# A change to a kernel

A Trainium2 kernel in Tile. Each change is traced through the code before it is run; then its result is given, and at the end why.

## The inputs

From the reference program:

~~~python
D_MODEL = 1024
BATCH = 1
SEQ = 256
DEPTH = 1
GRID_W = 64
CTX_LEN = 256
D_FOURIER = 512
F_GROUPS = 4
F_GROUP_DIM = D_FOURIER // F_GROUPS
D_RNN = 1024
RNN_HEADS = 8
RNN_BLOCK = D_RNN // RNN_HEADS
CONV_W = 4
CONV_LEFT = 2
LRU_C = 8.0
COL_R0 = D_FOURIER
COL_G0 = COL_R0 + D_RNN
COL_M0 = COL_G0 + D_RNN
D_IN = COL_M0 + 2 * D_MODEL
N_EXPERTS = 32
TOP_K = 4
D_EXPERT = 1024
SWIGLU_ALPHA = 1.702
SWIGLU_LIMIT = 7.0
MOE_BLOCK = 256
EPS = 1e-6
kernel_name = "hybrid_fnet_rglru_moe_dit_block"
_drawn_inputs = setup_inputs
def setup_inputs(seed: int = 0) -> dict:
    key = jax.random.key(seed)
    ks = jax.random.split(key, 32)
    f32 = jnp.float32
    nrm = lambda k, s, sc: jax.random.normal(k, s, f32) * sc
    u = jax.random.uniform(ks[16], (DEPTH, 2, D_RNN), f32, 0.9, 0.999)
    a0 = u ** (1.0 / LRU_C)
    lru_lambda = jnp.log(a0) - jnp.log1p(-a0)
    return {
        "x": nrm(ks[0], (BATCH, SEQ, D_MODEL), 1.0),
        "c": nrm(ks[1], (BATCH, D_MODEL), 1.0),
        "ctx": nrm(ks[2], (BATCH, CTX_LEN, D_MODEL), 1.0),
        "c_ctx": nrm(ks[3], (D_MODEL,), 1.0),
        "w_ada": nrm(ks[4], (DEPTH, D_MODEL, 6 * D_MODEL), 0.5 * D_MODEL ** -0.5),
        "b_ada": nrm(ks[5], (DEPTH, 6 * D_MODEL), 0.01),
        "norm1": 1.0 + nrm(ks[6], (DEPTH, D_MODEL), 0.02),
        "w_in": nrm(ks[7], (DEPTH, D_MODEL, D_IN), D_MODEL ** -0.5),
        "conv_w": nrm(ks[8], (DEPTH, CONV_W, D_RNN), CONV_W ** -0.5),
        "conv_b": nrm(ks[9], (DEPTH, D_RNN), 0.01),
        "gate_a_w": nrm(ks[10], (DEPTH, 2, RNN_HEADS, RNN_BLOCK, RNN_BLOCK), RNN_BLOCK ** -0.5),
        "gate_a_b": nrm(ks[11], (DEPTH, 2, D_RNN), 0.01),
        "gate_x_w": nrm(ks[12], (DEPTH, 2, RNN_HEADS, RNN_BLOCK, RNN_BLOCK), RNN_BLOCK ** -0.5),
        "gate_x_b": nrm(ks[13], (DEPTH, 2, D_RNN), 0.01),
        "lru_lambda": lru_lambda,
        "w_fourier": nrm(ks[14], (DEPTH, D_FOURIER, D_MODEL), D_FOURIER ** -0.5),
        "w_rnn": nrm(ks[15], (DEPTH, D_RNN, D_MODEL), D_RNN ** -0.5),
        "w_out": nrm(ks[17], (DEPTH, D_MODEL, D_MODEL), D_MODEL ** -0.5),
        "norm2": 1.0 + nrm(ks[18], (DEPTH, D_MODEL), 0.02),
        "w_router": nrm(ks[19], (DEPTH, D_MODEL, N_EXPERTS), D_MODEL ** -0.5),
        "b_router": nrm(ks[20], (DEPTH, N_EXPERTS), 0.01),
        "w_gu": nrm(ks[21], (DEPTH, N_EXPERTS, D_MODEL, 2 * D_EXPERT), D_MODEL ** -0.5),
        "b_gu": nrm(ks[22], (DEPTH, N_EXPERTS, 2 * D_EXPERT), 0.01),
        "w_down": nrm(ks[23], (DEPTH, N_EXPERTS, D_EXPERT, D_MODEL), D_EXPERT ** -0.5),
        "b_down": nrm(ks[24], (DEPTH, N_EXPERTS, D_MODEL), 0.01),
        "norm_f": 1.0 + nrm(ks[25], (D_MODEL,), 0.02),
    }
def setup_inputs(seed=0):
    import zlib
    import numpy as np
    out = dict(_drawn_inputs(seed))
    spreads = {}
    factors = {'norm1': 5.685,
     'conv_b': 3.313,
     'gate_a_b': 42.756,
     'gate_x_b': 33.135,
     'norm2': 13.02,
     'b_router': 31.158,
     'b_gu': 46.303,
     'b_down': 193.925,
     'norm_f': 22.294}
    for name, (base, spread) in spreads.items():
        noise = np.random.default_rng([zlib.crc32(name.encode()), seed]).standard_normal(out[name].shape)
        drawn = base * np.exp(spread * noise) if base else spread * noise
        out[name] = __import__('jax').numpy.asarray(drawn.astype(out[name].dtype))
    for name, factor in factors.items():
        out[name] = (out[name] * factor).astype(out[name].dtype)
    return out
~~~

## The kernel

This version passes the check below. Parts that the changes do not touch are left out, as marked.

~~~python
import math
from contextlib import ExitStack
import numpy as np
import concourse.bass as bass
import concourse.tile as tile
from concourse import mybir
from concourse._compat import with_exitstack
import concourse._compat as _compat
def _quiet(msg, *args, **kwargs):
    pass
_compat.warn_once_per_call_stack = _quiet
_compat.log.warn_once_per_call_stack = _quiet
F32 = mybir.dt.float32
F32R = mybir.dt.float32r
BF = mybir.dt.bfloat16
I32 = mybir.dt.int32
U32 = mybir.dt.uint32
AF = mybir.ActivationFunctionType
OP = mybir.AluOpType
AX = mybir.AxisListType
ET = mybir.EngineType
P = 128
T = 256
D = 1024
KD = D // P
DF = 512
NE = 32
TOPK = 4
FE = 1024
CAP = 64
MORE = 32
BOTH = CAP + MORE
EPS = 1e-6
ALPHA = 1.702
LIMIT = 7.0
SLOT = 2048
NSLOT = 19
NT2K = 8
CW = 256
LAST = NE
FIRST = 2
BIG = 3e38
LA = 4
WIDTH = 6
LAG = 0.5
ROOM = 1.7
SLACK = 0.5
SPARE = 2
ORDER = "g0 G0 a g1 a R1 M0 four0 a four1 G1 G2 g2 G3 a a a g3 R2 M1 a a M2 a g4 M3 M4 a g5 R3 a M5 M6 a a a g6 a g7 M7 f0 f1 f2 a r0 f3 r1 r2 r3 o0 o1 o2 o3"
KEEP = "777777775763354513242122"
BIAS = 8
HEAD = "ada0 R0 ada1 ada2 ada3 F0 ada4 F1 ada5 ada6 ada7"
STEPS = "p0 s0 l0 R0 p1 n0 s1 l1 p2 s2 l2 F0 p3 mR01 s3 mR02 l3 p4 mF02 F1 s4 mR03 mF03 l4 p5 mR04 s5 p6 mF14 l5 s6 p7 mF05 l6 mF15 s7 mR06 mF06 l7 mF07 mF17 mR07"
SPLIT = {"R0": "APVP", "F0": "VPVP", "F1": "APVP"}
WARM = 10
HEAD_END = 54.0
STEP = {"R": 5.1, "F": 2.6, "g": 2.6, "G": 2.6, "M": 2.6, "f": 2.6, "r": 2.6, "o": 2.6, "four": 2.6, "ada": 0.9}
def order_of(text):
    n = 0
    for w in text.split():
        if w == "a":
            yield "ada", n
            n += 1
        else:
            yield w.rstrip("0123456789"), int(w[-1])
S_C, S_CC, S_N1, S_N2, S_CW, S_CB, S_GA, S_GX, S_LAM, S_END = 0, 8, 16, 24, 32, 64, 72, 88, 104, 120
C_ID, C_UT, C_IO, C_END = 0, 128, 256, 512
B_CH, B_END = 512, 768
N_C = T // 2 + 1
@with_exitstack
def block_kernel(ctx: ExitStack, tc: tile.TileContext, x, cx, small, b_ada, w_ada0, w_ada, w_in, gate_w,
                 w_f, w_r, w_o, w_rt, b_rt, w_gu, b_gu, w_dn, b_dn, nf, c_a, c_b, out):
    nc = tc.nc
    V, S, G, PE = nc.vector, nc.scalar, nc.gpsimd, nc.tensor
    per = ctx.enter_context(tc.tile_pool(name="per", bufs=1))
    tmp = ctx.enter_context(tc.tile_pool(name="tmp", bufs=1))
    rng = ctx.enter_context(tc.tile_pool(name="rng", bufs=NSLOT))
    psp = ctx.enter_context(tc.tile_pool(name="psp", bufs=8, space=bass.MemoryType.PSUM))
    ctx.enter_context(tc.manual_schedule())
    def bank():
        return psp.tile([P, 512], F32, name="bank")
    def t2k(dt=F32):
        return tmp.tile([P, 512], dt, name="t2k", bufs=NT2K)
    def extra(name, shape=(P, 8 * 67)):
        return tmp.tile(list(shape), F32, name=name)
    def square_sum(src, acc):
        junk = tmp.tile([P, src.shape[-1]], BF, name="t2k", bufs=NT2K)
        S.activation(junk, src, AF.Square, accum_out=acc)
    now = [0.0]
    tf = {"A": 0.0, "V": 0.0, "P": 0.0, "D": 0.0}
    at = {}
    def book(e, cost, after=0.0):
        tf[e] = max(tf[e], now[0], after) + cost
        return tf[e]
    def least(after=0.0, **cost):
        return min(cost, key=lambda e: max(tf[e], now[0], after) + cost[e])
    free = [NSLOT]
    held = {}
    todo = []
    def slot(name, dt=F32):
        assert free[0] > 0, name
        free[0] -= 1
        t = rng.tile([P, SLOT], dt, name="slot")
        held[name] = t
        return t
    def drop(*names):
        for name in names:
            del held[name]
            free[0] += 1
    def load(name, src, a):
        t = slot(name)
        nc.sync.dma_start(out=t.rearrange("p (a f) -> p a f", a=a) if a > 1 else t, in_=src)
        at[name] = book("D", 2.92) + 2.0
    def pump(keep=0):
        while todo and free[0] > keep:
            load(*todo.pop(0))
    def get(name, a):
        while name not in held:
            load(*todo.pop(0))
        return held[name].rearrange("p (a f) -> p a f", a=a)
    w_of = {"R": (w_in, 2), "F": (w_in, 0), "G": (w_in, 6), "M": (w_in, 10), "r": (w_r, 0), "o": (w_o, 0)}
    seq = []
    for n, c in order_of(ORDER):
        seq.extend([((n, c), j) for j in range(1 if n in ("g", "four", "ada") else 2)])
    for w in HEAD.split():
        n, c = w.rstrip("0123456789"), int(w[-1])
        if n == "ada":
            todo.append((w, w_ada0[c], 1))
        else:
            todo.append((w, w_of[n][0][w_of[n][1] + c], 1))
    for it, j in seq:
        c = it[1]
# ... lines 133 to 149 left out
    ca = per.tile([P, C_END], F32, name="ca")
    nc.sync.dma_start(out=ca, in_=c_a)
    ident = ca[:, C_ID:C_ID + P]
    before = ca[:, C_UT:C_UT + P]
    iota1 = ca[:, C_IO:C_IO + T]
    xs = per.tile([P, 2, D], F32, name="xs")
# ... lines 156 to 160 left out
    b0 = t2k()[:2 * KD, :P]
# ... lines 162 to 164 left out
    def ada_bias(g):
        b4 = t2k()[:4]
        nc.sync.dma_start(out=b4, in_=b_ada[4 * g:4 * g + 4])
        return b4
    def hilo(hi, lo, src, n, after=0.0):
        ca, cv = 0.1 + 0.00083 * n, 0.1 + 0.00052 * n
        if least(after, A=ca, V=cv) == "A":
# ... lines 172 to 177 left out
        if least(t, V=cv, P=cp + LAG) == "V":
# ... lines 179 to 182 left out
    def mm3(p, l, r, start, stop):
        PE.matmul(p, lhsT=l[0], rhs=r[0], start=start, stop=False, skip_group_check=True)
        PE.matmul(p, lhsT=l[0], rhs=r[1], start=False, stop=False, skip_group_check=True)
        PE.matmul(p, lhsT=l[1], rhs=r[0], start=False, stop=stop, skip_group_check=True)
    pt = bank()
    PE.transpose(pt[:, :S_END], sm, ident[:S_END, :S_END])
    smT = per.tile([P, S_END], F32, name="smT")
    V.tensor_copy(smT, pt[:, :S_END])
    sg = tmp.tile([P, 16], F32, name="sg")
    S.activation(sg, smT[:, S_C:S_C + 16], AF.Sigmoid)
    sil = tmp.tile([P, KD, 32], F32, name="ct")
# ... lines 194 to 196 left out
    def rstd_of(ss, n):
        v = tmp.tile([P, 4, 4], F32, name="rs", bufs=3)[:, :, :n]
        V.tensor_scalar(v[:, 0], ss, 0.25 / D, 0.25 * EPS, op0=OP.mult, op1=OP.add)
        S.activation(v[:, 1], v[:, 0], AF.Sqrt)
        V.reciprocal(v[:, 2], v[:, 1])
        for t in range(n):
            V.scalar_tensor_tensor(v[:, 3, t:t + 1], v[:, 2, t:t + 1], v[:, 0, t:t + 1], v[:, 1, t:t + 1],
                                   op0=OP.mult, op1=OP.add)
        V.reciprocal(v[:, 3], v[:, 3])
        return v[:, 3]
    lam = smT[:, S_LAM:S_END]
    sp = per.tile([P, 2, 16], F32, name="sp")
    lw = tmp.tile([P, 4, 16], F32, name="lw")
# ... lines 210 to 228 left out
    ss = tmp.tile([P, 4], F32, name="ss", bufs=2)
# ... lines 230 to 235 left out
    rs = rstd_of(ss, 4)
    def normed(o):
        for t in range(2):
            S.activation(hx[:, t, o], xs[:, t, o], AF.Copy, scale=rs[:, t:t + 1])
        for t in range(2):
            V.tensor_scalar(hc[:, t, o], hc[:, t, o], rs[:, 2 + t:3 + t], None, op0=OP.mult)
    normed(slice(0, 2 * P))
    def ada_step(p, n, k):
        w = get(f"ada{n}", 4)
        for j in range(4):
            PE.matmul(p[32 * j:32 * j + 32], lhsT=sil[:, k, :], rhs=w[:, j], start=k == 0, stop=False,
                      skip_group_check=True)
        drop(f"ada{n}")
    def ada_end(p, b4, m):
        for j in range(4):
            PE.matmul(p[32 * j:32 * j + 32], lhsT=ident[0:4, j:j + 1].to_broadcast([4, 32]), rhs=b4,
                      start=False, stop=True, skip_group_check=True)
        S.activation(m, p, AF.Copy)
        return m
    def ada_cols(m):
        p = bank()
        for c in range(4):
            PE.transpose(p[:, c * P:(c + 1) * P], m[:, c * P:(c + 1) * P], ident)
        return p.rearrange("p (c v j r) -> p c v j r", c=4, v=2, j=2)
    def ada_row(m, j, dst, scale=1.0):
        p = bank()
        PE.matmul(p, lhsT=ident[:, 32 * j:32 * j + 1].to_broadcast([P, P]), rhs=m, start=True, stop=True)
        S.activation(dst, p, AF.Copy, scale=scale)
# ... lines 264 to 274 left out
        at[it, j] = hilo(t[:, 0], t[:, 1], raw, D, at.get(key, 0.0))
# ... lines 276 to 280 left out
    def hparts(k, i, o=0, n=T):
        return [h[:, k, o:o + n] for h in hT[i]]
    def pe_R(c, ks):
        if ks[0] == 0:
            bk_of["R", c] = [bank(), bank()]
        for k in ks:
            t = sp_of[("R", c), k // 4]
            for i in range(2):
                for a in range(2):
                    mm3(bk_of["R", c][i][:, a * T:(a + 1) * T], [t[:, s, k % 4, i * P:(i + 1) * P] for s in range(2)],
                        hparts(k, a), k == 0 and a == 0, k == KD - 1)
    def pe_w(it, j, acts):
        if j == 0:
            bk_of[it] = bank()
        t = sp_of[it, j]
        for k in range(4 * j, 4 * j + 4):
            for i in range(2):
                mm3(bk_of[it][:, i * T:(i + 1) * T], [t[:, s, k % 4, i * P:(i + 1) * P] for s in range(2)], acts(k),
                    k == 0 and i == 0, k == KD - 1)
    def pe_t(it, ks, acts):
        if ks[0] == 0:
            bk_of[it] = bank()
        for k in ks:
            t = sp_of[it, k // 4]
            for i in range(2):
                mm3(bk_of[it][:, i * T:(i + 1) * T], acts(k, i), [t[:, s, k % 4] for s in range(2)],
                    k == 0 and i == 0, k == KD - 1)
    def pe_f(it, j):
        if j == 0:
            bk_of[it] = bank()
        t = sp_of[it, 0]
        for g in range(4):
            mm3(bk_of[it][:, j * T:(j + 1) * T], [t[:, s, g, j * P:(j + 1) * P] for s in range(2)],
                [yTs[:, s, g] for s in range(2)], g == 0 and j == 0, g == 3)
    def two(p):
        return p.rearrange("p (a t) -> p a t", a=2)
    Z, U, A, L, GP, PG = {}, {}, {}, {}, {}, {}
    yl = None
    def tap(j, h):
        return smT[:, S_CW + j * KD + h:S_CW + j * KD + h + 1]
    def conv_z(c):
        ub = per.tile([P, 2, 512], F32, name="row")
# ... lines 323 to 334 left out
    def conv_u(h):
        e = V
        at["u", h] = book("V", 2.7, at["z", h])
        z, u = Z.pop(h), U[h]
        e.tensor_copy(z[:, 1:4, 0:2], z[:, 0:3, 64:66])
        e.tensor_copy(z[:, 0:3, 66:67], z[:, 1:4, 2:3])
        uu = u.rearrange("p (r l) -> p r l", r=8)
        e.tensor_scalar(uu, z[:, :, 0:64], tap(0, h), smT[:, S_CB + h:S_CB + h + 1], op0=OP.mult, op1=OP.add)
        for j in (1, 2, 3):
            e.scalar_tensor_tensor(uu, z[:, :, j:j + 64], tap(j, h), uu, op0=OP.mult, op1=OP.add)
    def gate_split(h):
        gw, us = [t2k(F32R), t2k(F32R)], [t2k(F32R), t2k(F32R)]
        key = f"gates{h // 4}"
        t = hilo(gw[0], gw[1], get(key, 4)[:, h % 4], 512, at[key])
        if h % 4 == 3:
            drop(key)
        at[("g", h), 0] = max(t, hilo(us[0], us[1], U[h], 512, at["u", h]))
        GP[h] = gw, us
    def pe_gates(h):
        gw, us = GP.pop(h)
        PG[h] = []
        for d in range(2):
            for i in range(2):
                p = bank()
                o = (2 * i + d) * P
                mm3(p, [g[:, o:o + P] for g in gw], us, True, True)
                PG[h].append(p)
    def lru_gates(h):
        if h % 2 == 0:
            L["a"] = slot(f"La{h}").rearrange("p (h d t) -> p h d t", h=2, d=2)
        A[h] = L["a"][:, h % 2]
        l = L[h] = slot(f"L{h}").rearrange("p (a d t) -> p a d t", a=2, d=2)
        for d in range(2):
            for i, s0 in ((0, S_GA), (1, S_GX)):
                c = s0 + d * KD + h
                S.activation(l[:, i, d], PG[h][2 * d + i], AF.Sigmoid, bias=smT[:, c:c + 1])
                t = book("A", 0.6)
            at["t", h] = book("P", 1.25, t)
            G.tensor_mul(l[:, 1, d], l[:, 1, d], U[h])
    def lru_decay(h):
        l = L[h]
        for d in range(2):
            c = d * KD + h
            S.activation(A[h][:, d], l[:, 0, d], AF.Exp, scale=sp[:, 1, c:c + 1])
            S.activation(l[:, 0, d], l[:, 0, d], AF.Tanh, scale=sp[:, 0, c:c + 1])
            at["d", h] = book("A", 1.25)
    def lru_sqrt(c):
        for h in (2 * c, 2 * c + 1):
            S.activation(L[h][:, 0], L[h][:, 0], AF.Sqrt)
            at["s", h] = book("A", 1.6)
    def lru_scan(h, d):
        l = L[h]
        V.scalar_tensor_tensor(l[:, 0, d], A[h][:, d], 1.0, l[:, 0, d], op0=OP.add, op1=OP.mult)
        V.tensor_mul(l[:, 0, d], l[:, 0, d], l[:, 1, d])
        a, b, y = A[h][:, d], l[:, 0, d], l[:, 1, d]
        if d == 0:
            V.tensor_tensor_scan(y, a, b, 0.0, op0=OP.mult, op1=OP.add)
        else:
            V.tensor_tensor_scan(y[:, T - 1::-1], a[:, T - 1::-1], b[:, T - 1::-1], 0.0, op0=OP.mult, op1=OP.add)
            V.tensor_tensor_scan(y[:, 2 * T - 1:T - 1:-1], a[:, 2 * T - 1:T - 1:-1], b[:, 2 * T - 1:T - 1:-1],
                                 y[:, 0:1], op0=OP.mult, op1=OP.add)
        at["sc", h, d] = book("V", 2.8)
    def lru_out(h):
        nonlocal yl
        l = L[h]
        if yl is None:
            yl = slot("yl").rearrange("p (k t) -> p k t", k=KD)
        e, n, cost = (V, "V", 0.4) if least(V=0.4, P=0.8) == "V" else (G, "P", 0.8)
        at["y", h] = book(n, cost, at["sc", h, 1])
        e.tensor_add(yl[:, h], l[:, 1, 0, T:], l[:, 1, 1, T:])
        drop(f"L{h}")
        if h % 2:
            drop(f"La{h - 1}")
# ... lines 408 to 443 left out
    def merge_slot(i):
        if i not in mg:
            mg[i] = slot(f"mg{i}").rearrange("p (k t) -> p k t", k=KD)
        return mg[i]
# ... lines 448 to 450 left out
    def add(level, needs, engines, f, *args):
        units.append((level, len(at) + len(units), needs, engines, f, args))
        units.sort(key=lambda u: u[0])
    def run_unit(force=False):
        for u in units:
            if all(k in at and (force or at[k] <= now[0] + SLACK) for k in u[2]) \
                    and (force or min(tf[e] for e in u[3]) < now[0] + ROOM):
                units.remove(u)
                u[4](*u[5])
                return True
        return False
    ada_p, ada_b = {}, {}
    g1b = None
    mod2 = per.tile([P, 2, KD], F32, name="mod2")
    wrt = tmp.tile([P, KD, NE], F32, name="gw")
    ss2 = tmp.tile([P, 2, 4], F32, name="ss2")
    pl = []
    def tokens(k, t):
        return hparts(k, 1, t * P, P)
    def x_half(k):
        return hparts(k, 1)
    def pre(it, j):
        n, c = it
        if n == "g":
            gate_split(c)
        elif n in w_of or n == "f":
            split_half(it, j)
    def mid(it, j):
# ... lines 479 to 483 left out
        elif n in "GM":
# ... lines 485 to 495 left out
        elif n == "ada":
# ... lines 497 to 501 left out
            if k == KD - 1:
                m = per.tile([P, 512], F32, name="m2") if g == 2 else t2k()
# ... lines 504 to 507 left out
        elif n in w_of:
            drop(f"{n}{c}s{j}")
    def ys_part(q):
        nonlocal ysp
        if not ysp:
            ysp = [slot(f"ys{s}", F32R).rearrange("p (k t) -> p k t", k=KD) for s in range(2)]
        o = slice(4 * q, 4 * q + 4)
        e, n, cost = (V, "V", 1.2) if least(V=1.2, P=2.3) == "V" else (G, "P", 2.3)
        e.tensor_mul(gl[:, o], gl[:, o], yl[:, o])
        at["ys", q] = hilo(ysp[0][:, o], ysp[1][:, o], gl[:, o], D, book(n, cost))
        if q:
            drop("gl", "yl")
# ... lines 520 to 605 left out
    ones = per.tile([P, P], F32, name="ones")
    V.memset(ones, 1.0)
    lb = per.tile([P, NE], F32, name="lb")
    bt = per.tile([3 * NE, 2 * FE], BF, name="bt")
    sel = per.tile([3 * NE, NE], BF, name="sel")
    brt = per.tile([1, NE], F32, name="brt")
    iota0 = per.tile([P, NE], F32, name="iota0")
    V.tensor_scalar(iota0, iota1[:, :NE], -1.0, None, op0=OP.add)
    def bias_load():
        raw = slot("bias")
        at["bias"] = book("D", 2.5) + 2.0
        for g in range(3):
            nc.sync.dma_start(out=raw[g * NE:(g + 1) * NE], in_=b_gu)
        V.tensor_add(sel, ident[:3 * NE, :NE], ident[:3 * NE, NE:2 * NE])
        V.tensor_add(sel, sel, ident[:3 * NE, 2 * NE:3 * NE])
# ... lines 621 to 633 left out
    def router_tables():
        p = bank()
        for k in range(KD):
            PE.matmul(p[:, :NE], lhsT=mod2[:, 0, k:k + 1].to_broadcast([P, P]), rhs=wrt[:, k, :],
                      start=k == 0, stop=False)
        PE.matmul(p[:, :NE], lhsT=ones[0:1, :], rhs=brt, start=False, stop=True)
        V.tensor_copy(lb, p[:, :NE])
        V.tensor_mul(wrt, wrt, mod2[:, 1].unsqueeze(2).to_broadcast([P, KD, NE]))
    def residual(c, p):
        s = slice(c * CW, (c + 1) * CW)
        q = t2k()
        for t in range(2):
            V.tensor_mul(q[:, t * T:(t + 1) * T], p[:, t], g1b[c // 2][:, (c % 2) * CW:(c % 2 + 1) * CW])
            V.tensor_add(xs[:, t, s], xs[:, t, s], q[:, t * T:(t + 1) * T])
            square_sum(xs[:, t, s], ss2[:, t, c:c + 1])
    lq = {}
    def logits_t(c, engines="V"):
        q = lq[c] = t2k()
        n = 2 * T // len(engines)
        pT = [bank()[:, :n] for _ in engines]
        for i in range(4):
            t, o = i // 2, i * P
            PE.transpose(pT[o // n][:, o % n:o % n + P], xs[:, t, (2 * c + i % 2) * P:(2 * c + i % 2 + 1) * P], ident)
        for i, e in enumerate(engines):
            if e == "A":
                S.activation(q[:, i * n:(i + 1) * n], pT[i], AF.Copy)
            else:
                V.tensor_copy(q[:, i * n:(i + 1) * n], pT[i])
    def logits(c):
        if not pl:
            pl.extend([bank(), bank()])
        q = lq.pop(c)
        for t in range(2):
            for i in range(2):
                k = 2 * c + i
                PE.matmul(pl[t][:, :NE], lhsT=q[:, (2 * t + i) * P:(2 * t + i + 1) * P], rhs=wrt[:, k, :],
                          start=k == 0, stop=k == KD - 1)
    def may_pre(it):
        return it[0] != "g" or at.get(("u", it[1]), 1e9) <= now[0] + 1.0
# ... lines 673 to 686 left out
    sel2 = tmp.tile([P, 2], F32, name="sel2")
    V.tensor_reduce(sel2, ident.rearrange("p (j r) -> p r j", j=4)[:, :2], op=OP.add, axis=AX.X)
    mod = per.tile([P, 2, 2, KD], F32, name="mod")
    def warm(n):
        p = bank()
        for _ in range(n):
            PE.matmul(p[:, :P], lhsT=ident, rhs=ident, start=True, stop=True)
    bc = tmp.tile([P, 2 * KD], F32, name="bc")
# ... lines 695 to 726 left out
    def low(c):
        v = hp.pop(c)
        for a in range(2):
            V.tensor_sub(hT[a][1][:, c], v[:, a * T:(a + 1) * T], hT[a][0][:, c])
# ... lines 731 to 736 left out
    def head_mm(it, c):
        ks = range(n_of[it], c + 1)
        n_of[it] = c + 1
        if it[0] == "R":
            pe_R(it[1], ks)
        else:
            pe_t(it, ks, tokens)
# ... lines 744 to 766 left out
                (V if b == "V" else G).tensor_sub(t[:, 1], raw[:, 4 * j:4 * j + 4], t[:, 0])
# ... lines 768 to 783 left out
    made = set()
    def prepare(n, force=False):
        for s in left[:n]:
            if s not in made and (force or may_pre(s[0]) and free[0] > SPARE):
                pre(*s)
                made.add(s)
    def ripe(s):
        return (s in made or s[0][0] in ("four", "ada")) and all(at.get(k, 1e9) <= now[0] + SLACK for k in needs(*s))
# ... lines 792 to 830 left out
    g2b = per.tile([P, D], F32, name="row")
# ... lines 832 to 838 left out
    lg = per.tile([P, 2, NE + TOPK], F32, name="lg")
    G.memset(lg[:, :, NE:], -BIG)
    v8 = per.tile([P, 2, 8], F32, name="v8")
    mr = per.tile([P, 2, NE + TOPK], F32, name="mr")
    msk = per.tile([P, 2, NE], F32, name="msk")
    wts = per.tile([P, 2, NE], F32, name="wts")
    pos = per.tile([P, 2, NE], F32, name="pos")
    ex = per.tile([P, 2, 4], F32, name="ex")
    sq = tmp.tile([P, 2], F32, name="sq")
    V.tensor_reduce(sq, ss2, op=OP.add, axis=AX.X)
# ... lines 849 to 855 left out
        V.max(out=v8[:, t], in_=lg[:, t, :NE])
    V.memset(v8[:, :, TOPK:], -BIG)
    for t in range(2):
        V.match_replace(out=mr[:, t], in_to_replace=v8[:, t], in_values=lg[:, t], imm_value=BIG)
    V.tensor_scalar(msk, mr[:, :, :NE], BIG, None, op0=OP.is_equal)
    PE.matmul(p[:, :NE], lhsT=before, rhs=msk[:, 0], start=True, stop=True)
    PE.matmul(p[:, NE:2 * NE], lhsT=before, rhs=msk[:, 1], start=True, stop=False)
    PE.matmul(p[:, NE:2 * NE], lhsT=ones, rhs=msk[:, 0], start=False, stop=True)
    for t in range(2):
        PE.matmul(pc[0:1, :NE], lhsT=ones[:, 0:1], rhs=msk[:, t], start=t == 0, stop=t == 1)
    V.scalar_tensor_tensor(pos, p[:, :2 * NE].rearrange("p (t e) -> p t e", t=2), 1.0, msk, op0=OP.add, op1=OP.mult)
    cnt = per.tile([1, NE], I32, name="cnt")
    def col(a, t, e):
        return a[:, t, e:e + 1] if e != "x" else cols[:, (2 if a is wts else 0) + t:(2 if a is wts else 0) + t + 1]
    def pick(e, s0, n):
        gm = tmp.tile([P, 2, BOTH], F32, name="gm", bufs=2)[:, :, :n]
        for t in range(2):
            V.tensor_scalar(gm[:, t], iota1[:, s0:s0 + n], col(pos, t, e), rs2[:, t:t + 1],
                            op0=OP.is_equal, op1=OP.mult)
        return gm
    def gather(gm, tiles):
        n = gm.shape[-1]
        ps = [bank(), bank()]
        xT = [t[:, k % 4 * n:(k % 4 + 1) * n] for t in tiles for k in range(4)]
        for k in range(KD):
            p = ps[k // 4][:, k % 4 * n:(k % 4 + 1) * n]
            for t in range(2):
                PE.matmul(p, lhsT=xs[:, t, k * P:(k + 1) * P], rhs=gm[:, t], start=t == 0, stop=t == 1)
        for k in range(KD):
            p = ps[k // 4][:, k % 4 * n:(k % 4 + 1) * n]
            if k % 2:
                S.activation(xT[k], p, AF.Identity, bias=mod2[:, 0, k:k + 1], scale=mod2[:, 1, k:k + 1])
            else:
                V.tensor_scalar(xT[k], p, mod2[:, 1, k:k + 1], mod2[:, 0, k:k + 1], op0=OP.mult, op1=OP.add)
        return xT
    def gate_banks(n):
        w = FE * n // P
        if n == 32:
            p = bank()
            return [p[:, :w], p[:, w:]]
        return [bank()[:, :w], bank()[:, :w]]
    def gate_up(e, ps, xT, n, ks):
        m = P // n
        w = FE // m
        for k in ks:
            wt = held[f"gu{e}.{k}"]
            for i, p in enumerate(ps):
                for j in range(m):
                    PE.matmul(p[j * n:(j + 1) * n], lhsT=xT[k], rhs=wt[:, i * FE + j * w:i * FE + (j + 1) * w],
                              start=k == 0 and (i == 0 or m == 2), stop=False, skip_group_check=True)
    def gate_bias(e, ps, n):
        one = sel[:, e:e + 1] if e != "x" else selx
        m = P // n
        w = FE // m
        for i, p in enumerate(ps):
            for j in range(m):
                PE.matmul(p[j * n:(j + 1) * n], lhsT=one.to_broadcast([3 * NE, n]),
                          rhs=bt[:, i * FE + j * w:i * FE + (j + 1) * w], start=False, stop=True,
                          skip_group_check=True)
    def swiglu(ps, g, s, u):
        w = ps[0].shape[-1]
        g, s, u = g[:, :w], s[:, :w], u[:, :w]
        V.tensor_scalar(g, ps[0], LIMIT, None, op0=OP.min)
        S.activation(s, g, AF.Sigmoid, scale=ALPHA)
        V.tensor_scalar(u, ps[1], LIMIT, -LIMIT, op0=OP.min, op1=OP.max)
        V.scalar_tensor_tensor(g, u, 1.0, g, op0=OP.add, op1=OP.mult)
        V.tensor_mul(g, g, s)
        return g
    def act_t(g, aT):
        w = g.shape[-1]
        p = bank()
        for c in range(w // P):
            PE.transpose(p[:, c * P:(c + 1) * P], g[:, c * P:(c + 1) * P], ident)
        V.tensor_copy(aT[:, :w], p[:, :w])
        return aT
    def down(e, aT, n):
        m = P // n
        w = D // m
        p = bank()
        for k in range(KD):
            wt = held[f"dn{e}.{k // 2}"]
            j, c = divmod(k, KD // m)
            o = c * P + j * n
            for h in range(m):
                PE.matmul(p[h * n:(h + 1) * n, :w], lhsT=aT[:, o:o + n],
                          rhs=wt[:, (k % 2) * D + h * w:(k % 2) * D + (h + 1) * w],
                          start=k == 0, stop=k == KD - 1, skip_group_check=True)
        return p[:, :w]
    def spread(gw, e, s0, n):
        for t in range(2):
            V.tensor_scalar(gw[t], iota1[:, s0:s0 + n], col(pos, t, e), col(wts, t, e),
                            op0=OP.is_equal, op1=OP.mult)
    def comb(gw, ct):
        p = bank()
        for t in range(2):
            PE.transpose(p[:gw.shape[-1], t * P:(t + 1) * P], gw[:, t], ident)
        V.tensor_copy(ct, p[:gw.shape[-1], :T])
        return ct
    def block_up(e, xT, g):
        n = xT[0].shape[-1]
        ps = gate_banks(n)
        gate_up(e, ps, xT, n, range(KD))
        gate_bias(e, ps, n)
        if n == CAP:
            return swiglu(ps, g, extra("b2")[:, :512], extra("b3")[:, :512])
        b = extra("b0")
        return swiglu(ps, g, b[:, :256], b[:, 256:512])
    def row_of(e):
        return CAP + MORE * (e - LAST + 3) if LAST - 3 <= e < LAST - 1 else e % 4 * MORE
    def more_down(e, g, aT):
        p = bank()
        for c in range(2):
            PE.transpose(p[:, c * P:(c + 1) * P], g[:, c * P:(c + 1) * P], ident)
        V.tensor_copy(aT, p[:, :256])
        p = down(e, aT, MORE)
        o = row_of(e)
        for j in range(4):
            V.tensor_mul(yx[j // 2][o:o + MORE, j % 2 * 256:(j % 2 + 1) * 256], p[j * MORE:(j + 1) * MORE],
                         g2b[j * MORE:(j + 1) * MORE, j * 256:(j + 1) * 256])
    def more_add(ct):
        for t in range(2):
            for j in range(2):
                PE.matmul(acc[t][j], lhsT=ct[:, t * P:(t + 1) * P], rhs=yx[j], start=False, stop=False,
                          skip_group_check=True)
    def block_down(e, s0, n, g):
        m = P // n
        w = D // m
        b = [extra(f"b{i}")[:, :512] for i in (0, 2, 3)]
        gwx = tmp.tile([P, 2, P], F32, name="gwx")[:, :, :n]
        ct = tmp.tile([P, T], F32, name="ctx")[:n]
        spread([gwx[:, t] for t in range(2)], e, s0, n)
        aT = act_t(g, b[0])
        comb(gwx, ct)
        p = down(e, aT, n)
        for j in range(m):
            h, o = divmod(j * w, 512)
            V.tensor_mul(b[1 + h][:n, o:o + w], p[j * n:(j + 1) * n], g2b[j * n:(j + 1) * n, j * w:(j + 1) * w])
        for t in range(2):
            for h in range(2):
                PE.matmul(acc[t][h], lhsT=ct[:, t * P:(t + 1) * P], rhs=b[1 + h][:n], start=False, stop=False,
                          skip_group_check=True)
    gm = pick(0, 0, CAP)
    V.tensor_copy(cnt, pc[0:1, :NE])
    xT = gather(gm, [t2k(), t2k()])
    for t in range(2):
        V.tensor_scalar(ex[:, t, 0:1], v8[:, t, 0:1], -1.0, None, op0=OP.mult)
        S.activation(wts[:, t], lg[:, t, :NE], AF.Exp, bias=ex[:, t, 0:1])
        V.scalar_tensor_tensor(wts[:, t], wts[:, t], 1.0, msk[:, t], op0=OP.mult, op1=OP.mult, accum_out=ex[:, t, 1:2])
        V.reciprocal(ex[:, t, 2:3], ex[:, t, 1:2])
        V.tensor_scalar(wts[:, t], wts[:, t], ex[:, t, 2:3], None, op0=OP.mult)
    acc = [[bank() for _ in range(2)] for _ in range(2)]
    bd = slot("bd")[:NE, :D]
    nc.sync.dma_start(out=bd, in_=b_dn)
    def add_start():
        wT = t2k()
        V.tensor_mul(bd, bd, g2b[:NE])
        p = bank()
        for t in range(2):
            PE.transpose(p[:NE, t * P:(t + 1) * P], wts[:, t], ident)
        V.tensor_copy(wT[:NE, :T], p[:NE, :T])
        for t in range(2):
            for j in range(2):
                s = slice(j * 512, (j + 1) * 512)
                PE.matmul(acc[t][j], lhsT=wT[:NE, t * P:(t + 1) * P], rhs=bd[:, s], start=False, stop=False,
                          skip_group_check=True)
                PE.matmul(acc[t][j], lhsT=ident, rhs=xs[:, t, s], start=False, stop=False, skip_group_check=True)
        drop("bd")
    _, counts = nc.values_load_multi_w_load_instructions(
        cnt, engines=[ET.PE, ET.Activation, ET.DVE],
        skip_runtime_bounds_check_because="a count of tokens, from 0 to 256 by construction")
    base = per.tile([P, NE], F32, name="base")
    posx = per.tile([P, 2, NE], F32, name="posx")
    more = per.tile([1, NE + 1], I32, name="more")
    lw2 = tmp.tile([NE, 4], F32, name="lw2")
    def leftover():
        p = bank()
        for t in range(2):
            PE.matmul(p[:NE, 0:1], lhsT=msk[:, t], rhs=ones[:, 0:1], start=t == 0, stop=t == 1)
        V.memset(base, float(BOTH))
        V.memset(base[:, :FIRST], float(CAP))
        PE.transpose(p[:NE, 1:2], base[0:1], ident[0:1, 0:1])
        V.tensor_copy(lw2[:, 3:4], p[:NE, 1:2])
        V.tensor_tensor(lw2[:, 0:1], p[:NE, 0:1], lw2[:, 3:4], op=OP.is_gt)
        for t in range(2):
            V.tensor_sub(posx[:, t], pos[:, t], base)
        p = bank()
        PE.matmul(p[:NE, 0:1], lhsT=before[:NE, :NE], rhs=lw2[:, 0:1], start=True, stop=True)
        PE.matmul(p[:NE, 1:2], lhsT=before[:NE, :NE], rhs=ones[:NE, 0:1], start=True, stop=True)
        V.tensor_copy(lw2[:, 1:3], p[:NE, 0:2])
        s2 = tmp.tile([NE, NE], F32, name="s2")
        V.tensor_scalar(s2, iota0[:NE], lw2[:, 1:2], lw2[:, 0:1], op0=OP.is_equal, op1=OP.mult)
        p = bank()
        PE.matmul(p[0:1, :NE], lhsT=lw2[:, 2:3], rhs=s2, start=True, stop=True)
        PE.matmul(p[0:1, NE:NE + 1], lhsT=lw2[:, 0:1], rhs=ones[:NE, 0:1], start=True, stop=True)
        V.tensor_copy(more, p[0:1, :NE + 1])
    cols = selx = nfb = None
    def last_slots():
        nonlocal cols, selx, nfb
        nfb = slot("nfb")[:, :D]
        nc.sync.dma_start(out=nfb, in_=bass.AP(tensor=nf.tensor, offset=nf.offset, ap=[[0, P], [1, D]]))
        n_more = nc.values_load(more[0:1, NE:NE + 1], min_val=0, max_val=NE,
                                skip_runtime_bounds_check_because="a count of experts by construction")
        with tc.If(n_more > 0):
            with tc.For_i(0, n_more) as i:
                e = nc.values_load(more[0:1, bass.ds(i, 1)], min_val=0, max_val=NE - 1,
                                   skip_runtime_bounds_check_because="the index of an expert by construction")
                for k in range(KD):
                    t = held[f"gux.{k}"] = rng.tile([P, SLOT], F32, name="slot")
                    nc.sync.dma_start(out=t, in_=w_gu[bass.ds(e * D + k * P, P), :])
                for k in range(KD // 2):
                    t = held[f"dnx.{k}"] = rng.tile([P, SLOT], F32, name="slot")
                    nc.sync.dma_start(out=t.rearrange("p (a f) -> p a f", a=2),
                                      in_=w_dn[bass.ds(e * FE + 2 * k * P, 2 * P), :].rearrange("(a p) f -> p a f", p=P))
                cols = tmp.tile([P, 4], F32, name="cols")
                for t in range(2):
                    V.tensor_copy(cols[:, t:t + 1], posx[:, t, bass.ds(e, 1)])
                    V.tensor_copy(cols[:, 2 + t:3 + t], wts[:, t, bass.ds(e, 1)])
                work = rng.tile([P, SLOT], F32, name="slot")
                selx = tmp.tile([3 * NE, 1], BF, name="selx")
                V.tensor_copy(selx, sel[:, bass.ds(e, 1)])
                for s0, n in ((0, CAP), (CAP, CAP), (2 * CAP, CAP)):
                    b0 = extra("b0")
                    x = gather(pick("x", s0, n), [b0[:, :256], b0[:, 256:512]])
                    block_down("x", s0, n, block_up("x", x, work[:, :512]))
    def add_pair(e, ct):
        for t in range(2):
            for j in range(2):
                PE.matmul(acc[t][j], lhsT=ct[:, t * P:(t + 1) * P], rhs=yp[j], start=e == 1, stop=False,
                          skip_group_check=True)
    yx = [extra(n)[:, :512] for n in ("b2", "b3")]
    for y in yx:
        G.memset(y, 0.0)
    gwx = tmp.tile([P, 2, P], F32, name="gwx")
    G.memset(gwx, 0.0)
    for e in range(LAST):
        pump()
        while f"gu{e}.{KD - 1}" not in held:
            load(*todo.pop(0))
        i = e % 2
        if i == 0 or e == LAST - 1:
            gw = tmp.tile([P, 2, P], F32, name="gw")
        if e == LAST - 1:
            g2h = t2k()
            for j in range(2):
                r = slice(j * CAP, (j + 1) * CAP)
                G.tensor_copy(g2h[r], g2b[r, j * 512:(j + 1) * 512])
        if e + 1 < LAST:
            gm = pick(e + 1, 0, BOTH)
        if e < LAST - 2:
            spread([gw[:, t, i * CAP:(i + 1) * CAP] for t in range(2)], e, 0, CAP)
        elif e == LAST - 1:
            for h in range(2):
                spread([gw[:, t, h * CAP:(h + 1) * CAP] for t in range(2)], e, 0, CAP)
        four = e > FIRST and e % 4 == 1 or e == LAST - 1
        if four:
            ctx4 = comb(gwx, tmp.tile([P, T], F32, name="ctx"))
        ps = gate_banks(CAP)
        for k in range(KD):
            gate_up(e, ps, [q[:, :CAP] for q in xT], CAP, [k])
            if e < FIRST:
                drop(f"gu{e}.{k}")
                pump()
        gate_bias(e, ps, CAP)
        if e == LAST - 1:
            more_add(ctx4)
        g = swiglu(ps, t2k(), t2k(), t2k())
        xN = xT
        if e + 1 < LAST:
            xN = gather(gm, [t2k(), t2k()])
        if e >= FIRST:
            b1 = extra("b1")
            gx = b1[:, :256]
            with tc.If(counts[e] > CAP):
                block_up(e, [q[:, CAP:] for q in xT], gx)
            for k in range(KD):
                drop(f"gu{e}.{k}")
        xT = xN
        pump()
        while f"dn{e}.{KD // 2 - 1}" not in held:
            load(*todo.pop(0))
        if e == 3:
            leftover()
        if e == 5:
            add_start()
        aT = act_t(g, t2k())
        if e and i == 0:
            add_pair(e - 1, ct)
        if four and e < LAST - 1:
            more_add(ctx4)
        if e >= FIRST:
            o = row_of(e)
            if four:
                gwx = tmp.tile([P, 2, P], F32, name="gwx")
                if e == LAST - 1:
                    G.memset(gwx, 0.0)
            spread([gwx[:, t, o:o + MORE] for t in range(2)], e, CAP, MORE)
            if e == LAST - 2:
                spread([gwx[:, t, :CAP] for t in range(2)], e, 0, CAP)
        if i:
            ct = comb(gw, tmp.tile([P, T], F32, name="ct"))
        elif e < LAST - 2:
            yp = [t2k(), t2k()]
        p = down(e, aT, CAP)
        if e == LAST - 1:
            yl = t2k()
            V.tensor_mul(yl, p, g2h)
        else:
            y = yp if e < LAST - 2 else yx
            for j in range(2):
                r = slice(j * CAP, (j + 1) * CAP)
                V.tensor_mul(y[j][i * CAP:(i + 1) * CAP], p[r], g2b[r, j * 512:(j + 1) * 512])
        if e >= FIRST:
            with tc.If(counts[e] > CAP):
                more_down(e, gx, b1[:, 256:512])
                if e == LAST - 1:
                    more_add(comb(gwx, tmp.tile([P, T], F32, name="ctx")))
        for k in range(KD // 2):
            drop(f"dn{e}.{k}")
    last_slots()
    for t in range(2):
        for j in range(2):
            h = slice(j * CAP, (j + 1) * CAP)
            PE.matmul(acc[t][j], lhsT=ct[h, t * P:(t + 1) * P], rhs=yl[h], start=False, stop=True,
                      skip_group_check=True)
    ss3 = tmp.tile([P, 4], F32, name="ss", bufs=2)
    S.activation(ss2[:, 0, 0:1], ss2[:, 0, 0:1], AF.Sqrt)
    parts = [(t, j, slice(j * 512, (j + 1) * 512)) for t in range(2) for j in range(2)]
    for t, j, s in parts:
        square_sum(acc[t][j], ss3[:, 2 * t + j:2 * t + j + 1])
        if (t, j) != (1, 1):
            V.tensor_mul(xs[:, t, s], acc[t][j], nfb[:, s])
    s2 = tmp.tile([P, 2], F32, name="sq")
    V.tensor_reduce(s2, ss3.rearrange("p (t j) -> p t j", t=2), op=OP.add, axis=AX.X)
    rs3 = rstd_of(s2, 2)
    for t, j, s in parts:
        r = rs3[:, t:t + 1]
        if (t, j) == (1, 1):
            V.scalar_tensor_tensor(xs[:, t, s], acc[t][j], r, nfb[:, s], op0=OP.mult, op1=OP.mult)
        elif j == 0:
            S.activation(xs[:, t, s], xs[:, t, s], AF.Copy, scale=r)
        else:
            V.tensor_scalar(xs[:, t, s], xs[:, t, s], r, None, op0=OP.mult)
        nc.sync.dma_start(out=out[t * P:(t + 1) * P, s], in_=xs[:, t, s])
# ... lines 1199 to 1211 left out
def _tiles(w, c):
    k, n = w.shape[0] // P, w.shape[1] // c
    return w.reshape(k, P, n, c).transpose(2, 1, 0, 3).reshape(n, P, k * c)
def _layout(inputs):
# ... lines 1216 to 1220 left out
    r = {
        "x": a["x"].reshape(T, D),
        "ctx": a["ctx"].reshape(T, D),
        "small": np.concatenate(rows, 0),
        "b_ada": a["b_ada"].reshape(12, 512),
# ... lines 1226 to 1243 left out
def kernel(**inputs):
    import concourse.bacc as _bacc
    from concourse.bass_utils import run_bass_kernel_spmd as _run
    arrays = {f"in_{k}": v for k, v in _layout(inputs).items()}
    nc = _bacc.Bacc("TRN2", target_bir_lowering=False, num_devices=1)
    args = [nc.dram_tensor(k, v.shape, mybir.dt.from_np(v.dtype), kind="ExternalInput").ap()
            for k, v in arrays.items()]
    args.append(nc.dram_tensor("out_0", (T, D), F32, kind="ExternalOutput").ap())
    with tile.TileContext(nc) as tc:
        block_kernel(tc, *args)
    r = _run(nc, [arrays], core_ids=[0])
    return r.results[0]["out_0"].reshape(1, T, D)
~~~

## The check

Each version is built for the chip and then run in the instruction-level simulator with its race detector on. The run must end, and the outputs must be finite and agree with the reference within bounds. A version can fail by a data race, a semaphore race, a deadlock, NaN or inf, wrong values, a read of memory that it has not written, or a refusal by the build. The simulator fills memory that was never written with NaN and refuses most reads of bytes that still belong to an earlier tile. Tile gives a tile its slot at its first write; tiles of one tag take their slots in the order in which the code first writes them, while other ready work may be reordered; a deadlock over slots is found when the kernel is built. The race detector takes semaphore waits and drains, with what follows from them, as order. Queue order serves between TensorE's matmuls and transposes, except in the row-tile case below; on another engine it does not order a compute instruction's write after an earlier compute instruction's read, whatever the distance. It also counts as data races, when nothing orders them, two engines on one PSUM bank and 32-partition quadrant, reads included; two matmuls from different row tiles of one tiling mode into one bank and quadrant; and two Pool instructions in which different Q7 cores both read or both write the same 16 partitions, the cores being counted from each operand's start partition. A wait on an engine's compute instruction covers its earlier compute instructions. Most reads of SBUF or PSUM bytes last written under another tensor's name are refused, padding included.

## Change 1, to the kernel above

~~~diff
--- before.py
+++ after.py
@@ -28,8 +28,8 @@
 TOPK = 4
 FE = 1024
 CAP = 64
-MORE = 32
-BOTH = CAP + MORE
+SUB = 32
+BOTH = 3 * SUB
 EPS = 1e-6
 ALPHA = 1.702
 LIMIT = 7.0
@@ -960,23 +960,10 @@
             return swiglu(ps, g, extra("b2")[:, :512], extra("b3")[:, :512])
         b = extra("b0")
         return swiglu(ps, g, b[:, :256], b[:, 256:512])
-    def row_of(e):
-        return CAP + MORE * (e - LAST + 3) if LAST - 3 <= e < LAST - 1 else e % 4 * MORE
-    def more_down(e, g, aT):
-        p = bank()
-        for c in range(2):
-            PE.transpose(p[:, c * P:(c + 1) * P], g[:, c * P:(c + 1) * P], ident)
-        V.tensor_copy(aT, p[:, :256])
-        p = down(e, aT, MORE)
-        o = row_of(e)
+    def rows_of(p, y, o):
         for j in range(4):
-            V.tensor_mul(yx[j // 2][o:o + MORE, j % 2 * 256:(j % 2 + 1) * 256], p[j * MORE:(j + 1) * MORE],
-                         g2b[j * MORE:(j + 1) * MORE, j * 256:(j + 1) * 256])
-    def more_add(ct):
-        for t in range(2):
-            for j in range(2):
-                PE.matmul(acc[t][j], lhsT=ct[:, t * P:(t + 1) * P], rhs=yx[j], start=False, stop=False,
-                          skip_group_check=True)
+            V.tensor_mul(y[j // 2][o:o + SUB, j % 2 * 256:(j % 2 + 1) * 256], p[j * SUB:(j + 1) * SUB],
+                         g2b[j * SUB:(j + 1) * SUB, j * 256:(j + 1) * 256])
     def block_down(e, s0, n, g):
         m = P // n
         w = D // m
@@ -1077,10 +1064,26 @@
                     b0 = extra("b0")
                     x = gather(pick("x", s0, n), [b0[:, :256], b0[:, 256:512]])
                     block_down("x", s0, n, block_up("x", x, work[:, :512]))
-    def add_pair(e, ct):
+    def add_rows(ct, y, start=False, stop=False):
         for t in range(2):
             for j in range(2):
-                PE.matmul(acc[t][j], lhsT=ct[:, t * P:(t + 1) * P], rhs=yp[j], start=e == 1, stop=False,
+                PE.matmul(acc[t][j], lhsT=ct[:, t * P:(t + 1) * P], rhs=y[j], start=start, stop=stop,
+                          skip_group_check=True)
+    def block_third(e, b4):
+        b = extra("b0")
+        gw3 = b[:, :2 * CAP].rearrange("p (t c) -> p t c", t=2)
+        ct3 = b[:CAP, 256:512]
+        for t in range(2):
+            V.tensor_scalar(gw3[:, t].rearrange("p (h c) -> p h c", h=2),
+                            iota1[:, 2 * SUB:3 * SUB].unsqueeze(1).to_broadcast([P, 2, SUB]), col(pos, t, e),
+                            col(wts, t, e), op0=OP.is_equal, op1=OP.mult)
+        aT = act_t(b4[:, :256], b4[:, 256:])
+        comb(gw3, ct3)
+        rs = [slice(j * SUB, (j + 1) * SUB) for j in range(2)]
+        rows_of(down(e, aT, SUB), [b4[r] for r in rs], 0)
+        for t in range(2):
+            for j in range(2):
+                PE.matmul(acc[t][j], lhsT=ct3[rs[j], t * P:(t + 1) * P], rhs=b4[rs[j]], start=False, stop=False,
                           skip_group_check=True)
     yx = [extra(n)[:, :512] for n in ("b2", "b3")]
     for y in yx:
@@ -1091,44 +1094,61 @@
         pump()
         while f"gu{e}.{KD - 1}" not in held:
             load(*todo.pop(0))
-        i = e % 2
-        if i == 0 or e == LAST - 1:
-            gw = tmp.tile([P, 2, P], F32, name="gw")
-        if e == LAST - 1:
-            g2h = t2k()
+        if e + 1 < LAST:
+            gm = pick(e + 1, 0, BOTH)
+        if e < FIRST:
+            if e == 0:
+                gw = tmp.tile([P, 2, P], F32, name="gw")
+            spread([gw[:, t, e * CAP:(e + 1) * CAP] for t in range(2)], e, 0, CAP)
+            ps = gate_banks(CAP)
+            for k in range(KD):
+                gate_up(e, ps, [q[:, :CAP] for q in xT], CAP, [k])
+                drop(f"gu{e}.{k}")
+                pump()
+            gate_bias(e, ps, CAP)
+            g = swiglu(ps, t2k(), t2k(), t2k())
+            xT = gather(gm, [t2k(), t2k()])
+            pump()
+            while f"dn{e}.{KD // 2 - 1}" not in held:
+                load(*todo.pop(0))
+            aT = act_t(g, t2k())
+            if e == 0:
+                yp = [t2k(), t2k()]
+            else:
+                ct = comb(gw, tmp.tile([P, T], F32, name="ct"))
+            p = down(e, aT, CAP)
             for j in range(2):
                 r = slice(j * CAP, (j + 1) * CAP)
-                G.tensor_copy(g2h[r], g2b[r, j * 512:(j + 1) * 512])
-        if e + 1 < LAST:
-            gm = pick(e + 1, 0, BOTH)
-        if e < LAST - 2:
-            spread([gw[:, t, i * CAP:(i + 1) * CAP] for t in range(2)], e, 0, CAP)
-        elif e == LAST - 1:
-            for h in range(2):
-                spread([gw[:, t, h * CAP:(h + 1) * CAP] for t in range(2)], e, 0, CAP)
-        four = e > FIRST and e % 4 == 1 or e == LAST - 1
-        if four:
-            ctx4 = comb(gwx, tmp.tile([P, T], F32, name="ctx"))
-        ps = gate_banks(CAP)
-        for k in range(KD):
-            gate_up(e, ps, [q[:, :CAP] for q in xT], CAP, [k])
-            if e < FIRST:
-                drop(f"gu{e}.{k}")
-                pump()
-        gate_bias(e, ps, CAP)
-        if e == LAST - 1:
-            more_add(ctx4)
-        g = swiglu(ps, t2k(), t2k(), t2k())
+                V.tensor_mul(yp[j][e * CAP:(e + 1) * CAP], p[r], g2b[r, j * 512:(j + 1) * 512])
+            for k in range(KD // 2):
+                drop(f"dn{e}.{k}")
+            continue
+        i, final = (e - FIRST) % 4, e >= LAST - 2
+        if i == 0:
+            gw = tmp.tile([P, 2, P], F32, name="gw")
+            if e > FIRST:
+                gwx = tmp.tile([P, 2, P], F32, name="gwx")
+        spread([gw[:, t, i * SUB:(i + 1) * SUB] for t in range(2)], e, 0, SUB)
+        if final:
+            spread([gw[:, t, (i + 2) * SUB:(i + 3) * SUB] for t in range(2)], e, SUB, SUB)
+        else:
+            spread([gwx[:, t, i * SUB:(i + 1) * SUB] for t in range(2)], e, SUB, SUB)
+        ps = gate_banks(SUB)
+        gate_up(e, ps, [q[:, :SUB] for q in xT], SUB, range(KD))
+        gate_bias(e, ps, SUB)
+        q, r = t2k(), t2k()
+        g = swiglu(ps, q[:, :256], r[:, :256], r[:, 256:])
+        aT = q[:, 256:]
         xN = xT
         if e + 1 < LAST:
             xN = gather(gm, [t2k(), t2k()])
-        if e >= FIRST:
-            b1 = extra("b1")
-            gx = b1[:, :256]
-            with tc.If(counts[e] > CAP):
-                block_up(e, [q[:, CAP:] for q in xT], gx)
-            for k in range(KD):
-                drop(f"gu{e}.{k}")
+        b1, b4 = extra("b1"), per.tile([P, 512], F32, name="m2")
+        with tc.If(counts[e] > SUB):
+            block_up(e, [q[:, SUB:2 * SUB] for q in xT], b1[:, :256])
+            with tc.If(counts[e] > 2 * SUB):
+                block_up(e, [q[:, 2 * SUB:] for q in xT], b4[:, :256])
+        for k in range(KD):
+            drop(f"gu{e}.{k}")
         xT = xN
         pump()
         while f"dn{e}.{KD // 2 - 1}" not in held:
@@ -1137,46 +1157,26 @@
             leftover()
         if e == 5:
             add_start()
-        aT = act_t(g, t2k())
-        if e and i == 0:
-            add_pair(e - 1, ct)
-        if four and e < LAST - 1:
-            more_add(ctx4)
-        if e >= FIRST:
-            o = row_of(e)
-            if four:
-                gwx = tmp.tile([P, 2, P], F32, name="gwx")
-                if e == LAST - 1:
-                    G.memset(gwx, 0.0)
-            spread([gwx[:, t, o:o + MORE] for t in range(2)], e, CAP, MORE)
-            if e == LAST - 2:
-                spread([gwx[:, t, :CAP] for t in range(2)], e, 0, CAP)
-        if i:
+        act_t(g, aT)
+        if i == 0:
+            add_rows(ct, yp, start=e == FIRST)
+            if e > FIRST:
+                add_rows(ctx4, yx)
+            yp = yx if final else [t2k(), t2k()]
+        if i == 3 or e == LAST - 1:
             ct = comb(gw, tmp.tile([P, T], F32, name="ct"))
-        elif e < LAST - 2:
-            yp = [t2k(), t2k()]
-        p = down(e, aT, CAP)
-        if e == LAST - 1:
-            yl = t2k()
-            V.tensor_mul(yl, p, g2h)
-        else:
-            y = yp if e < LAST - 2 else yx
-            for j in range(2):
-                r = slice(j * CAP, (j + 1) * CAP)
-                V.tensor_mul(y[j][i * CAP:(i + 1) * CAP], p[r], g2b[r, j * 512:(j + 1) * 512])
-        if e >= FIRST:
-            with tc.If(counts[e] > CAP):
-                more_down(e, gx, b1[:, 256:512])
-                if e == LAST - 1:
-                    more_add(comb(gwx, tmp.tile([P, T], F32, name="ctx")))
+            if i == 3:
+                ctx4 = comb(gwx, tmp.tile([P, T], F32, name="ctx"))
+        rows_of(down(e, aT, SUB), yp, i * SUB)
+        with tc.If(counts[e] > SUB):
+            aT = act_t(b1[:, :256], b1[:, 256:512])
+            rows_of(down(e, aT, SUB), yx, (i + 2 if final else i) * SUB)
+            with tc.If(counts[e] > 2 * SUB):
+                block_third(e, b4)
         for k in range(KD // 2):
             drop(f"dn{e}.{k}")
+    add_rows(ct, yx, stop=True)
     last_slots()
-    for t in range(2):
-        for j in range(2):
-            h = slice(j * CAP, (j + 1) * CAP)
-            PE.matmul(acc[t][j], lhsT=ct[h, t * P:(t + 1) * P], rhs=yl[h], start=False, stop=True,
-                      skip_group_check=True)
     ss3 = tmp.tile([P, 4], F32, name="ss", bufs=2)
     S.activation(ss2[:, 0, 0:1], ss2[:, 0, 0:1], AF.Sqrt)
     parts = [(t, j, slice(j * 512, (j + 1) * 512)) for t in range(2) for j in range(2)]
~~~

### Trace

1. The diff, hunk by hunk.
 - Constants: `MORE` becomes `SUB = 32`, and `BOTH = 3 * SUB` is still 96.
 - `row_of`, `more_down` and `more_add` go. `rows_of(p, y, o)` writes four 32-row pieces to `y[j // 2]`.
 - `add_pair` becomes `add_rows(ct, y, start, stop)`. `block_third` is new: tag `b0`, `b4`, K=32 matmuls into `acc`.
 - Loop top: experts 0 and 1 get their own path ending in `continue`. The others use 32-token blocks, `i = (e - FIRST) % 4`, tags `gw`, `gwx`, `t2k`, `b1`, `m2`, and nested Ifs.
 - Loop bottom: `add_rows` at `i == 0`, `comb` at `i == 3` or the last expert, two nested Ifs, then `add_rows(ct, yx, stop=True)` before `last_slots()`. The `yl` matmuls go.

2. Experts 0 and 1. At e=0, `gw` columns 0:64 are spread; at e=1, 64:128. `yp` gets rows 0:64 and then 64:128, each over 512 columns, because `down` with n=64 returns width 512. `ct = comb(gw, ...)` at e=1 reads 128 written columns. e=0 uses the 64-wide gather and e=1 slices `[:, :CAP]` of a 96-wide one. Nothing unwritten is read.

3. 32-wide gate. `gate_banks(32)` gives both halves of one bank, 256 columns each. In `gate_up`, m=4 and w=256; at k=0 the i=0 matmul of each quadrant has start, clearing that bank's bits there. The i=1 matmul has start False and finds clear bits in its own columns, so it overwrites. The Trainium skill describes exactly this idiom: first_mm only on the first matmul of a bank and quadrant, disjoint columns after. Could VectorE read `ps[0]` while TensorE still writes `ps[1]` in the same bank? Both are slices of one tile, and Tile orders same-bank pairs of two engines within a tensor, so the read follows the bias matmuls.

4. Activation layout. `g` is `q[:, :256]`, with row j*32+token and feature j*256+column. `act_t` makes two transposes into one bank and copies 256 columns to `q[:, 256:]`, disjoint from `g`. In `down`, k=5 gives j=2, c=1, o=128+64=192: features 2*256+128=640=5*128. This matches `wt` block k. The output is four quadrants of 256 columns, which `rows_of` scales by `g2b[j*32.., j*256..]`, matching h. One PSUM input and one SBUF input are legal for VectorE.

5. Groups. e=2..5 have i=0..3, and so on up to 26..29; 30 and 31 are final with i=0,1.
 - e=2: `add_rows(ct, yp, start=True)` adds experts 0 and 1 and opens `acc`; `yp` is then new. No earlier instruction writes `acc`, and `add_start` comes at e=5.
 - e=5: `ct` and `ctx4` are combed after all four 32-column pieces of `gw` and `gwx` are spread.
 - e=6: both are added before `rows_of` touches `yx` for the new group.
 - e=30: group 26..29 is added, then `yp = yx`. `gw` columns: e=30 fills 0:32 and 64:96, e=31 fills 32:64 and 96:128. Rows of `yx` follow the same offsets via `i + 2`.
 `yx` rows of an expert without overflow hold zeros from the memset or finite older rows, times zero weights.

6. At e=30 a new `gwx` tile is named but never written before `last_slots`. Is that a slot held for ever? A slot is given at the first write, so this tile takes none, and the previous `gwx` had its last read in `comb` at e=29.

7. Slots of `t2k`, 8. At a middle expert: `xT` 2, `q`, `r` 2, next gather 2, `yp` 2, giving 8. `r` ends at `swiglu`, `q` at `down`, and `xT` at the first If, all earlier in code than the next requests. At i=0 the old `yp` is read before the new one is written. At e=5 `wT` fits once `xT` and `r` are over. At e=1: `yp` 2, `xT` 2, three for swiglu, gather 2 make 9, but `s` and `u` end before the gather's first write. No cycle.

8. PSUM tags: `acc` takes 4 of 8; the gate takes 1 or 2, the gather 2, and transposes and `down` are short. All reads that free a bank stand before the next request.

9. The Ifs. `counts` is loaded on PE, Activation and DVE; the bodies use only those three engines, no DMA or Pool. `b1` and `b4` are written under `counts[e] > SUB` and `> 2 * SUB` and read under the same conditions. Widths: `q[:, 64:]` of 96 gives 32. `b0` in the first `block_up` ends before the inner one starts. Tag `m2` reuses the ada row tile, whose writers and readers stand before the loop as far as printed (`mid` is partly left out).

10. `block_third`. `gw3` is 128 columns of `b0`, written twice 32 per t from `iota1[:, 64:96]`; `comb` gives 64 rows to `ct3`, two copies of the same 32. `rows_of` puts output columns 0:512 in `b4[0:32]` and 512:1024 in `b4[32:64]`. Does this overwrite `aT` in `b4[:, 256:]` early? The multiply reads `down`'s bank, so it waits for the matmuls that read `aT`. lhsT and rhs share partitions j*32, a legal start.

11. Row tiles. j=0 writes `acc[t][0]` from row tile 0, j=1 writes `acc[t][1]` from row tile 32: different banks. The other K=32 writes into `acc[t][1]` are `bd` from row tile 0 in `add_start`. Is there a wait between? After `add_start`, `act_t` is copied by VectorE after TensorE's transposes, and `down` waits on that copy; a wait covers earlier TensorE work. An e=3 third block is separated likewise by the next swiglu, and an e=4 one by VectorE's copy to `wT` in `add_start`, which follows TensorE's transposes and which the `bd` matmuls wait for. At e=31 the third block is followed directly by `add_rows` with K=128, another tiling mode, so the one-mode row-tile rule does not apply, and queue order serves.

12. The tail. `add_rows(ct, yx, stop=True)` now precedes `last_slots`, which requests tags `b2` and `b3`; the last reads of `yx` are therefore earlier in code, so no slot cycle. Later `block_down` matmuls have start False and add to set bits; the Trainium skill says last_mm has no observable effect. `base` stays 64 for experts 0 and 1 and 96 beyond, matching the tokens now covered: three blocks of 32.

13. Weighing. No fault was found in indices, slots or order. The riskiest new access is the row-tile-32 matmul `lhsT=ct3[rs[j], ...]` into `acc[t][1]`, closed against `add_start` by the copy `V.tensor_copy(aT[:, :w], p[:, :w])` that `down` waits for. The remaining doubt is the builder's treatment of `b4` across nested Ifs. The forecast is a pass.

Verdict before the run: it passes the check (chance of passing: 80 in 100).

### Result

The version passed the check.

## Why change 1 passed

A near version failed with a data race:

~~~text
PsumBankConflict: PSUM bank conflict (core 0): PE WRITE(bank_3125) and the earlier PE WRITE(bank_3125) both use PSUM bank 1, partitions 0-31, and nothing orders them: the earlier instruction is PE instruction #5396 and engine PE is only synchronized with PE instructions through #5395. PSUM collision: two Tensor Engine matmuls from different row tiles (stationary operands at SBUF partitions 0 and 32, tiling mode 32x128) write the same PSUM bank quadrant (partitions 0-127 and 0-127) without ordering. The PE array runs different row tiles of one tiling mode concurrently; on trn2 this is NRT error 1004 (PSUM_COLLISION) at 4 or more fp32 columns per matmul and silently wrong sums at 1-2 columns.
[cut]
~~~

From that version to this one (the hunks that bear on the fault; one other is left out):

~~~diff
--- before.py
+++ after.py
@@ -1070,23 +1070,20 @@
                 PE.matmul(acc[t][j], lhsT=ct[:, t * P:(t + 1) * P], rhs=y[j], start=start, stop=stop,
                           skip_group_check=True)
-    def block_third(e, g, aT):
+    def block_third(e, b4):
         b = extra("b0")
-        gw3 = b[:, :256].rearrange("p (t c) -> p t c", t=2)
-        ct3 = b[:, 256:512]
-        for t in range(2):
-            V.tensor_scalar(gw3[:, t].rearrange("p (h c) -> p h c", h=4),
-                            iota1[:, 2 * SUB:3 * SUB].unsqueeze(1).to_broadcast([P, 4, SUB]), col(pos, t, e),
+        gw3 = b[:, :2 * CAP].rearrange("p (t c) -> p t c", t=2)
+        ct3 = b[:CAP, 256:512]
+        for t in range(2):
+            V.tensor_scalar(gw3[:, t].rearrange("p (h c) -> p h c", h=2),
+                            iota1[:, 2 * SUB:3 * SUB].unsqueeze(1).to_broadcast([P, 2, SUB]), col(pos, t, e),
                             col(wts, t, e), op0=OP.is_equal, op1=OP.mult)
-        p = act_t(g, aT)
+        aT = act_t(b4[:, :256], b4[:, 256:])
         comb(gw3, ct3)
-        p = down(e, aT, SUB)
-        for h in range(4):
-            r = slice(h * SUB, (h + 1) * SUB)
-            V.tensor_mul(g[r], p[r], g2b[r, h * 256:(h + 1) * 256])
-        for t in range(2):
-            for h in (0, 2, 1, 3):
-                r = slice(h * SUB, (h + 1) * SUB)
-                PE.matmul(acc[t][h // 2][:, h % 2 * 256:(h % 2 + 1) * 256], lhsT=ct3[r, t * P:(t + 1) * P],
-                          rhs=g[r], start=False, stop=False, skip_group_check=True)
+        rs = [slice(j * SUB, (j + 1) * SUB) for j in range(2)]
+        rows_of(down(e, aT, SUB), [b4[r] for r in rs], 0)
+        for t in range(2):
+            for j in range(2):
+                PE.matmul(acc[t][j], lhsT=ct3[rs[j], t * P:(t + 1) * P], rhs=b4[rs[j]], start=False, stop=False,
+                          skip_group_check=True)
     yx = [extra(n)[:, :512] for n in ("b2", "b3")]
     for y in yx:
~~~

The likeliest break was `block_third`, whose last matmuls contract only 32 rows and so run on single row tiles of the PE array. The rule, given by the message and by the Trainium skill's PSUM page: matmuls from different row tiles of one tiling mode may not write one PSUM bank and quadrant unordered, and queue order does not serve there.

In the near version, `for h in (0, 2, 1, 3)` sends `ct3[r]` from partitions 0, 64, 32 and 96 into `acc[t][h // 2]`. So h=0 and h=1 share `acc[t][0]`, and h=2 and h=3 share `acc[t][1]`. Separate 256-column halves do not help, because the bank is the unit. The message's pair, partitions 0 and 32, fits h=0 and h=1; which `t` it was is not named.

The passing version folds the result to 64 rows with `rows_of(down(e, aT, SUB), [b4[r] for r in rs], 0)`. Its matmul `lhsT=ct3[rs[j], t * P:(t + 1) * P]` writes `acc[t][j]`, so row tile 0 meets only `acc[t][0]` and row tile 32 only `acc[t][1]` within the block. The other 32-row writer, `lhsT=wT[:NE, ...]` in `add_start`, also reaches `acc[t][1]`, from row tile 0. At e=5 it is separated from the block by `act_t`'s VectorE copy, which `down` waits for.

On a chip. No chip run of this version is shown, and a pass in the simulator leaves that open.

The trace in hindsight. Step 11 decided it: it paired each row tile with its own `acc` bank, then looked for other 32-row writers and found `bd` in `add_start`. The recount agrees: k=5 in step 4 gives j=2, c=1, o=192 and feature 640; step 7's sums are 8 and 9; step 5's `gw` columns at e=30 and e=31 fill all 128. Step 9 rested in part on `mid`, partly left out, for the earlier life of tag `m2`. The result settles, for this checker, step 13's doubt about `b4` across nested Ifs.

To carry over. When a change adds matmuls that contract 32 rows into shared accumulators, list for each PSUM bank and quadrant the start partition of every such stationary operand; two different ones of one tiling mode in one bank and quadrant need a wait or an explicit drain between them, even with disjoint columns.
